# A change to a kernel

A Trainium2 kernel in Tile. Each change is traced through the code before it is run; then its result is given, and at the end why.

## The inputs

From the reference program:

~~~python
D_MODEL = 1024
BATCH = 1
SEQ = 1024
DEPTH = 2
DEC_BATCH = 1
DEC_SEQ = 32
PAST_LEN = 128
CHUNK = 64
N_META = 16
Q_BLOCK = 128
SCAN_BLOCK = 64
EPS = 1e-6
L2_EPS = 1e-6
GROUP_W = D_MODEL // 4
MIX_W = 4 * GROUP_W
A_HEADS = 4
A_NOPE = 64
A_ROPE = 32
A_V = GROUP_W // A_HEADS
A_QRANK = 192
A_KVRANK = 128
A_SCALE = (A_NOPE + A_ROPE) ** -0.5
ROPE_BASE = 10000.0
B_HEADS = 4
B_HD = GROUP_W // B_HEADS
B_W_LORA = 64
B_A_LORA = 64
B_G_LORA = 128
B_GN_EPS = 64e-5
C_HEADS = 4
C_P = GROUP_W // C_HEADS
C_GROUPS = 2
C_N = 64
C_CONV = 4
C_CONV_CH = GROUP_W + 2 * C_GROUPS * C_N
D_HEADS = 4
D_DK = GROUP_W // D_HEADS
D_DV = GROUP_W // D_HEADS
D_CONV = 4
D_CONV_CH = 3 * GROUP_W
D_FF = 2816
FFN_CONV = 3
A_COLS = A_QRANK + A_KVRANK + A_ROPE
B_COLS = 3 * GROUP_W + B_W_LORA + B_A_LORA + B_G_LORA
C_COLS = GROUP_W + C_CONV_CH + C_HEADS
D_COLS = D_CONV_CH + GROUP_W + 2 * D_HEADS
IN_COLS = A_COLS + B_COLS + C_COLS + D_COLS
_first_inputs = setup_inputs
~~~

The reference program's inputs, by name, type and shape:

~~~text
x_prompt: float32 [1, 1024, 1024]
x_sample: float32 [1, 32, 1024]
cache_mla_ckv: float32 [2, 1, 128, 128]
cache_mla_krope: float32 [2, 1, 128, 32]
state_rwkv: float32 [2, 1, 4, 64, 64]
state_rwkv_shift: float32 [2, 1, 1024]
state_ssd: float32 [2, 1, 4, 64, 64]
state_ssd_conv: float32 [2, 1, 3, 512]
state_gdn: float32 [2, 1, 4, 64, 64]
state_gdn_conv: float32 [2, 1, 3, 768]
state_ffn_conv: float32 [2, 1, 2, 5632]
meta_tokens: float32 [16, 1024]
norm1_g: float32 [2, 1024]
w_in: float32 [2, 1024, 3180]
a_gq: float32 [2, 192]
a_wuq: float32 [2, 192, 384]
a_gkv: float32 [2, 128]
a_wuk: float32 [2, 128, 256]
a_wuv: float32 [2, 128, 256]
a_gout: float32 [2, 256]
b_mu: float32 [2, 1024]
b_w0: float32 [2, 256]
b_w2: float32 [2, 64, 256]
b_a0: float32 [2, 256]
b_a2: float32 [2, 64, 256]
b_g2: float32 [2, 128, 256]
b_kk: float32 [2, 256]
b_ka: float32 [2, 256]
b_rk: float32 [2, 4, 64]
b_gnw: float32 [2, 256]
b_gnb: float32 [2, 256]
c_convw: float32 [2, 4, 512]
c_convb: float32 [2, 512]
c_dtb: float32 [2, 4]
c_alog: float32 [2, 4]
c_d: float32 [2, 4]
c_gnorm: float32 [2, 256]
d_convw: float32 [2, 4, 768]
d_alog: float32 [2, 4]
d_dtb: float32 [2, 4]
d_gnorm: float32 [2, 64]
w_out: float32 [2, 1024, 1024]
norm2_g: float32 [2, 1024]
f_wup: float32 [2, 1024, 5632]
f_convw: float32 [2, 3, 5632]
f_wdown: float32 [2, 2816, 1024]
final_g: float32 [1024]
~~~

## The kernel

This version passes the check below. Parts that the changes do not touch are left out, as marked.

~~~python
import math
import numpy as np
import concourse.bass as bass
import concourse.tile as tile
from concourse import mybir
F32 = mybir.dt.float32
F32R = mybir.dt.float32r
AF = mybir.ActivationFunctionType
ALU = mybir.AluOpType
AX = mybir.AxisListType
PSUM = bass.MemoryType.PSUM
DRAM = bass.MemoryType.DRAM
P = 128
DM = 1024
KD = 8
DEPTH = 2
NS = 32
NM = 16
NPR = 1040
GX = 4
TX = NS + GX + NPR
XS = NS + GX
HS = 48
TH = HS + NPR
XBLK = [(0, 372), (372, 320), (692, 384)]
HBLK = [(0, 384), (384, 320), (704, 384)]
NBLK = 3
BATCH = [(0, 0, 3), (0, 3, 3), (1, 6, 3), (1, 9, 2), (2, 11, 3), (2, 14, 3)]
NSLOT = 17
DFF = 2816
NFF = 22
FG = [(3 * i, 3) for i in range(6)] + [(18, 2), (20, 2)]
NF = 5
RB = 0.4
RC = 2.0
RD = 0.0
HPO = 3000
SPB = 7
NFB = 1
NTB = 2
EPS = 1e-6
A_SCALE = 96 ** -0.5
DEC = math.exp(-0.5)
BIG = 2.0 ** 62
NEG = -1e30
SIDES = ("right", "left")
B_ORDER = [f"b{i}" for i in (6, 7, 0, 1, 2, 3, 4, 5)]
FIRST = B_ORDER[:NF]
_A, _B, _C, _D = 0, 352, 1376, 2148
CPERM = [64 * (2 * g + a) + d for a in range(2) for g in range(2) for d in range(64)]
# ... lines 51 to 68 left out
WIN = _win_cols()
WIN_ORDER = ["lat", "ql0", "mix"] + [f"b{i}" for i in range(8)] + [f"d{i}" for i in range(8)] + [f"c{i}" for i in range(6)]
WIN_IDX = {n: i for i, n in enumerate(WIN_ORDER)}
NWIN = len(WIN_ORDER)
_V = {}
# ... lines 74 to 80 left out
NV = _nv
_W = {}
# ... lines 83 to 86 left out
NW = _nw
_C0 = {}
_nc0 = 0
for _n, _k in (("ones", 128), ("cst", 8), ("ident", 128), ("blk", 128), ("mb", 256), ("mk", 256), ("mm", 128), ("sneg", 64),
               ("bd16", 64), ("m16", 64), ("i16", 256), ("scan", 256), ("selD", 256), ("selC", 256), ("selc", 12), ("perm", 32), ("oneh", 4)):
    _C0[_n] = (_nc0, _k)
    _nc0 += _k
NC0 = _nc0
def _consts():
    c = np.zeros((P, NC0), np.float32)
    def put(n, a):
        o, k = _C0[n]
        a = np.asarray(a, np.float32).reshape(a.shape[0], -1)
        assert a.shape[1] == k, (n, a.shape, k)
        c[:a.shape[0], o:o + k] = a
    put("ident", np.eye(128))
    b = np.kron(np.eye(2), np.ones((64, 64)))
    put("blk", b)
# ... lines 105 to 110 left out
    d2 = lambda x: np.concatenate([x, x], 0)
    put("mb", d2(np.concatenate([-strict * seg, incl * seg, -strict, incl], 1)))
    put("mk", d2(np.concatenate([strict * seg, incl * seg, strict, incl], 1)))
    put("mm", d2(np.concatenate([(1 - incl * seg) * NEG, (1 - incl) * NEG], 1)))
# ... lines 115 to 147 left out
def _rope_tables():
    half = 16
    inv = np.power(np.float32(10000.0), -np.arange(half, dtype=np.float32) / np.float32(half)).astype(np.float32)
    pos = np.zeros(TH, np.float32)
    pos[:NS] = 128 + np.arange(NS)
    pos[HS:] = np.arange(NPR) - NM
    ang = (pos[None, :] * inv[:, None]).astype(np.float32)
    cos, sin = np.cos(ang), np.sin(ang)
    c32 = np.concatenate([cos, cos], 0)
    s32 = np.concatenate([-sin, sin], 0)
    return np.stack([np.tile(c32, (4, 1)), np.tile(s32, (4, 1))], 1).astype(np.float32)
MPB = dict(u=9, U=3, v=2, i=4, w=9, w1=2, w2=1, w4=1, w5=1, xc=2, a0=1, ld=1, k=4, st=3)
MPD = dict(u=12, U=4, v=3, i=5, w=4, w1=2, w2=1, w4=1, w5=1, xc=2, ld=1, k=4, st=3)
PMB = dict(g="g", c="ch", i="i", t="b")
PMD = dict(g="d", c="e", i="i", t="d")
PMC = dict(g="e", c="e")
MPC = dict(u=12, v=3, w=2, ld=1, st=3)
PMA = dict(c="ch")
APB = dict(Q=3, nmx=3, st=3)
AQB = dict(araw=2, at=5)
ARB = dict(at=2, pt=3, oc=2)
class Net:
    def __init__(self, nc, tc, io):
        self.nc, self.tc, self.io = nc, tc, io
        self.pk = 0
        self.n = 0
        self.prev = {}
    def nm(self, s):
        self.n += 1
        return f"{s}_{self.n}"
    def cc(self, n, lo=0, k=None, p0=0, p1=P):
        o, kk = _C0[n]
        k = kk - lo if k is None else k
        return self.const[p0:p1, o + lo:o + lo + k]
    def vec(self, n, i, p0=0, p1=P):
        o, k = _V[n]
        return self.vecs[p0:p1, o + i:o + i + 1]
    def vecr(self, n):
        o, k = _V[n]
        return self.vecs[:, o:o + k]
    def wv(self, n, i, p0=0, p1=P):
        o, k = _W[n]
        return self.drv[p0:p1, o + i:o + i + 1]
    def wvr(self, n):
        o, k = _W[n]
        return self.drv[:, o:o + k]
    def one(self, p0=0, p1=P):
        return self.cc("cst", 0, 1, p0, p1)
    def act(self, out, in_, f, scale=1.0, bias=0.0):
        self.nc.scalar.activation(out, in_, f, bias=bias, scale=scale)
    def mm(self, out, lhsT, rhs, start=True, stop=True):
        self.nc.tensor.matmul(out, lhsT, rhs, start=start, stop=stop)
    def tt(self, out, a, b, op):
        self.nc.vector.tensor_tensor(out, a, b, op=op)
    def mul(self, out, a, b):
        self.nc.vector.tensor_tensor(out, a, b, op=ALU.mult)
    def stt(self, out, a, s, b, op0, op1):
        self.nc.vector.scalar_tensor_tensor(out, a, s, b, op0=op0, op1=op1)
    def ts(self, out, a, s1, s2=None, op0=ALU.mult, op1=None):
        if s2 is None:
            self.nc.vector.tensor_scalar(out, a, s1, None, op0=op0)
        else:
            self.nc.vector.tensor_scalar(out, a, s1, s2, op0=op0, op1=op1)
    def cp(self, out, in_):
        self.nc.vector.tensor_copy(out, in_)
    def acp(self, out, in_):
        self.nc.scalar.copy(out, in_)
    def dma(self, out, in_):
        self.nc.sync.dma_start(out=out, in_=in_)
    def rsqrt(self, out, in_, scale, eps, tmp):
        p0, p1 = 0, out.shape[0]
        self.act(tmp, in_, AF.Ln, scale=scale, bias=self.cc("cst", eps, 1, p0, p1))
        self.act(out, tmp, AF.Exp, scale=-0.5)
    def sigmoid_from_exp(self, out, e):
        self.ts(e, e, BIG, 1.0, ALU.min, ALU.add)
        self.act(e, e, AF.Ln)
        self.act(out, e, AF.Exp, scale=-1.0)
    def split(self, hi, lo, src, on_act=True, pool=False):
        if on_act:
            self.nc.scalar.copy(hi, src)
        else:
            self.nc.vector.tensor_copy(hi, src)
        (self.nc.gpsimd if pool else self.nc.vector).tensor_tensor(lo, src, hi.bitcast(F32), op=ALU.subtract)
    def load_w(self, src, n=1024, act_hi=True, pool=None):
        raw = self.wp.tile([P, 1024], F32, tag="wraw", name=self.nm("wraw"))
        if pool is None:
            hi = self.wp.tile([P, 1024], F32R, tag="whi", name=self.nm("whi"))
            lo = self.wp.tile([P, 1024], F32R, tag="wlo", name=self.nm("wlo"))
        else:
            hi = pool.tile([P, TX], F32R, tag="g", name=self.nm("gwh"))
            lo = pool.tile([P, TX], F32R, tag="g", name=self.nm("gwl"))
        self.dma(raw[:, :n], src)
        self.split(hi[:, :n], lo[:, :n], raw[:, :n], act_hi)
        return hi, lo
    def dense(self, ps, w, xs, c0, n, off=0, first=True, last=True):
        hi, lo = w
        nk = len(xs)
        for k, (xh, xl) in enumerate(xs):
            a, b = off + k * P, off + (k + 1) * P
            self.mm(ps, hi[:, a:b], xh[:, c0:c0 + n], start=first and k == 0, stop=False)
            self.mm(ps, hi[:, a:b], xl[:, c0:c0 + n], start=False, stop=False)
            self.mm(ps, lo[:, a:b], xh[:, c0:c0 + n], start=False, stop=last and k == nk - 1)
    def open_h(self, side):
        self.hp = self.new("hp", dict(h=16), side=side)
    def h_tiles(self):
        return [(self.hp.tile([P, TH], F32R, tag="h", name=self.nm("hh")),
                 self.hp.tile([P, TH], F32R, tag="h", name=self.nm("hl"))) for _ in range(KD)]
    def mean_sq(self, xt, c0, n):
        t = lambda tag: self.sp.tile([P, 384], F32, tag=tag, name=self.nm(tag))
        accs = []
        for e in range(2):
            acc = t("na")
            self.act(acc[:, :n], xt[4 * e][:, c0:c0 + n], AF.Square)
            accs.append(acc)
            for k in range(4 * e + 1, 4 * e + 4):
                sq = t("nt")
                self.act(sq[:, :n], xt[k][:, c0:c0 + n], AF.Square)
                (self.nc.vector, self.nc.gpsimd)[e].tensor_tensor(acc[:, :n], acc[:, :n], sq[:, :n], op=ALU.add)
        ps = self.pp.tile([P, 512], F32, tag="g", name=self.nm("nps"))
        for e in range(2):
            self.mm(ps[:, :n], self.cc("ones"), accs[e][:, :n], e == 0, e == 1)
        r = accs[0]
        self.rsqrt(r[:, :n], ps[:, :n], 1.0 / DM, 1, accs[1][:, :n])
        return r
    def norm(self, xt, g, hs, b, padded):
        c0, n = XBLK[b]
        r = self.mean_sq(xt, c0, n)
        for k in range(KD):
            t = self.sp.tile([P, 384], F32, tag="nt", name=self.nm("nt"))
            self.stt(t[:, :n], xt[k][:, c0:c0 + n], self.vec(g, k), r[:, :n], ALU.mult, ALU.mult)
            hi, lo = hs[k]
            if not padded:
                parts = [(0, n, c0)]
            elif b == 0:
                self.nc.gpsimd.memset(hi[:, NS:HS].bitcast(F32), 0.0)
                self.nc.gpsimd.memset(lo[:, NS:HS].bitcast(F32), 0.0)
                parts = [(0, NS, 0), (XS, n - XS, HS)]
            else:
                parts = [(0, n, HBLK[b][0])]
            for s0, m, d0 in parts:
                self.split(hi[:, d0:d0 + m], lo[:, d0:d0 + m], t[:, s0:s0 + m], pool=k % 2)
    def w_in(self, l, names, hs, done):
        for nme in names:
            f = self.w_in_tile(l, nme, hs, done)
            for b in range(NBLK):
                f(b)
                yield
    def w_in_tile(self, l, nme, hs, done, pool=None):
        with self.tc.high_priority(HPO):
            w = self.load_w(self.io["win"][l, WIN_IDX[nme]], pool=pool)
        def block(b):
            c0, n = HBLK[b]
            ps = self.pp.tile([P, 512], F32, tag="d", name=self.nm("dps"))
            self.dense(ps[:, :n], w, hs, c0, n)
            with self.tc.high_priority(HPO):
                done(nme, b, n, ps)
        return block
    def raw_tile(self, nme, b, n, ps, hist, h):
        rt = self.sp.tile([P, 388], F32, tag="s", name=self.nm("rt"))
        if b == 0:
            self.nc.gpsimd.tensor_copy(rt[:, 3 - h:3], hist)
        else:
            pn = HBLK[b - 1][1]
            self.nc.gpsimd.tensor_copy(rt[:, 3 - h:3], self.prev[nme][:, 3 + pn - h:3 + pn])
        self.acp(rt[:, 3:3 + n], ps[:, :n])
        self.prev[nme] = rt
        return rt
    def last_cols(self, rt, b, n, h, out_s, out_p):
        if b == 0:
            self.nc.gpsimd.tensor_copy(out_s, rt[:, 3 + NS - h:3 + NS])
        if b == NBLK - 1:
            self.nc.gpsimd.tensor_copy(out_p, rt[:, 3 + n - h:3 + n])
    def done_b(self, nme, b, n, ps):
        i = int(nme[1:])
        rt = self.raw_tile(nme, b, n, ps, self.vec("bsh", i), 1)
        o = self.sp.tile([P, 388], F32, tag="s", name=self.nm("po"))
        self.act(o[:, :n], ps[:, :n], AF.Identity, scale=self.wv("omu", i))
        self.stt(o[:, :n], rt[:, 2:2 + n], self.vec("mu", i), o[:, :n], ALU.mult, ALU.add)
        if b == 0:
            self.nc.gpsimd.memset(o[:, NS:HS], 0.0)
        self.last_cols(rt, b, n, 1, self.osh[:, 0, i:i + 1], self.osh[:, 1, i:i + 1])
        self.dma(self.bin[b][:, i, :n], o[:, :n])
    def silu_from(self, o, x, n):
        e = self.sp.tile([P, 388], F32, tag="s", name=self.nm("se"))
        self.act(e[:, :n], x, AF.Exp, scale=-1.0)
        self.sigmoid_from_exp(e[:, :n], e[:, :n])
        self.mul(o[:, :n], x, e[:, :n])
    def done_conv(self, nme, b, n, ps, i, hist, cw, bias, ocv, dst):
        o0, _ = _V[hist]
        rt = self.raw_tile(nme, b, n, ps, self.vecs[:, o0 + 3 * i:o0 + 3 * i + 3], 3)
        t = self.sp.tile([P, 388], F32, tag="s", name=self.nm("ct"))
        if bias is None:
            self.act(t[:, :n], ps[:, :n], AF.Identity, scale=self.vec(cw, 4 * i + 3))
        else:
            self.act(t[:, :n], ps[:, :n], AF.Identity, scale=self.vec(cw, 4 * i + 3), bias=self.vec(bias, i))
        for w in (2, 1, 0):
            self.stt(t[:, :n], rt[:, w:w + n], self.vec(cw, 4 * i + w), t[:, :n], ALU.mult, ALU.add)
        o = self.sp.tile([P, 388], F32, tag="s", name=self.nm("po"))
        self.silu_from(o, t[:, :n], n)
        if b == 0:
            self.nc.gpsimd.memset(o[:, NS:HS], 0.0)
        self.last_cols(rt, b, n, 3, ocv[:, 0, i, :], ocv[:, 1, i, :])
        self.dma(dst, o[:, :n])
    def done_z(self, b, n, ps, dst):
        o = self.sp.tile([P, 388], F32, tag="s", name=self.nm("po"))
        self.silu_from(o, ps[:, :n], n)
        self.dma(dst, o[:, :n])
    def done_d(self, nme, b, n, ps):
        i = int(nme[1:])
        dst = self.din[b][:, i, :n]
        if i < 6:
            self.done_conv(nme, b, n, ps, i, "dhist", "dcw", None, self.odc, dst)
        else:
            self.done_z(b, n, ps, dst)
    def done_c(self, nme, b, n, ps):
        i = int(nme[1:])
        dst = self.cin[b][:, i, :n]
        if i in (2, 3):
            self.done_z(b, n, ps, dst)
        else:
            self.done_conv(nme, b, n, ps, i if i < 2 else i - 2, "chist", "ccw", "ccb", self.occ, dst)
    def done_a(self, nme, b, n, ps):
        c0 = HBLK[b][0]
        i = ("lat", "ql0", "mix").index(nme)
        r = 96 if i == 2 else P
        t = self.sp.tile([P, 388], F32, tag="s", name=self.nm("pa"))
        self.acp(t[0:r, :n], ps[0:r, :n])
        if i == 2:
            self.cp(self.sm[96:108, c0:c0 + n], ps[96:108, :n])
            self.smalls(b)
        self.dma(self.ain[b][0:r, i, :n], t[0:r, :n])
    def smalls(self, b):
        c0, n = HBLK[b]
        tmp = self.sp.tile([P, 388], F32, tag="s", name=self.nm("sm2"))
        q = lambda t, i: t[32 * i:32 * i + 12]
        S = self.sm[:, c0:c0 + n]
        raw, sp, beta, cum = q(S, 3), q(S, 0), q(S, 1), q(S, 2)
        tmp = tmp[:, :n]
        self.act(q(tmp, 1), raw, AF.Exp, scale=-1.0)
        self.sigmoid_from_exp(beta, q(tmp, 1))
        self.act(q(tmp, 0), raw, AF.Identity, bias=self.vec("smb", 0, 96, 108))
        self.act(sp, q(tmp, 0), AF.Abs)
        self.act(sp, sp, AF.Exp, scale=-1.0)
        self.act(sp, sp, AF.Ln, bias=self.one(0, 12))
        self.stt(sp, q(tmp, 0), 0.0, sp, ALU.max, ALU.add)
        self.ts(q(tmp, 2), sp, self.wv("nal", 0, 0, 12))
        for bi, (blk, s0, ns) in enumerate(BATCH):
            if blk == b:
                w = 64 * ns
                cs = slice(64 * s0 - c0, 64 * s0 - c0 + w)
                self.nc.vector.tensor_tensor_scan(cum[:, cs], self.cc("scan", 0 if bi == 0 else 64, w, 64, 76),
                                                  q(tmp, 2)[:, cs], 0.0, op0=ALU.mult, op1=ALU.add)
        if b == 0:
            self.cols = self.smp.tile([P, NSLOT, 6], F32, tag="cols", name=self.nm("cols"))
        s0, ns = c0 // 64, n // 64
        for src, sel, c, k in ((self.sm[64:76], (64, 76), 0, 4), (self.sm[0:12], (0, 12), 4, 2)):
            ps = self.pp.tile([P, 512], F32, tag="e", name=self.nm("colp"))
            pv = ps[:, :ns * k].rearrange("p (s c) -> p s c", c=k)
            for half in range(2):
                for s in range(ns):
                    self.mm(pv[64 * half:64 * half + 64, s], src[:, 64 * (s0 + s):64 * (s0 + s) + 64],
                            self.cc("selc", 6 * half + c, k, *sel))
            self.cp(self.cols[:, s0:s0 + ns, c:c + k], pv)
    def attn_setup(self, l):
        a = self.ap
        t = lambda tag, shape, a=a: a.tile(shape, F32, tag=tag, name=self.nm(tag))
        q = self.aq
        self.wuq0 = t("wuq0", [P, 512], q)
        self.wuq1 = t("wuq1", [P, 512], q)
        self.wukv = t("wukv", [P, 512], q)
        self.dma(self.wuq0, self.io["wuq"][l, 0:128])
        self.dma(self.wuq1[0:64], self.io["wuq"][l, 128:192])
        self.dma(self.wukv, self.io["wukv"][l])
        self.K = t("K", [P, 4, 1200])
        self.V = t("V", [P, 11, 2, 192])
        self.nc.gpsimd.memset(self.V[:, :, :, 64:128], 1.0)
        self.Q = {}
        self.cn = t("cn", [P, TH], q)
        cckv = t("cckv", [P, 128], q)
        self.dma(cckv, self.io["cckv"][l])
        ckr = t("ckr", [P, 128], q)
        self.dma(ckr[64:96], self.io["ckr"][l])
        self.nc.gpsimd.memset(self.K[96:128], 0.0)
        self.nc.gpsimd.tensor_copy(self.K[96:100], self.cc("oneh", 0, 4, 96, 100).unsqueeze(2).to_broadcast([4, 4, 1200]))
        self.cp(self.K[64:96, :, NPR:NPR + 128], ckr[64:96].unsqueeze(1).to_broadcast([32, 4, 128]))
        self.k_nope(cckv, 0, 128, NPR)
        self.v_tile(cckv[:, 0:128], 128, 9)
    def k_nope(self, src, s0, n, dst):
        for p in range(2):
            ps = self.pp.tile([P, 512], F32, tag="g", name=self.nm("kps"))
            self.mm(ps[:, :n], self.wukv[:, 128 * p:128 * p + 128], src[:, s0:s0 + n])
            self.acp(self.K[0:64, 2 * p, dst:dst + n], ps[0:64, :n])
            self.acp(self.K[0:64, 2 * p + 1, dst:dst + n], ps[64:128, :n])
    def v_tile(self, src, n, i):
        ps = self.pp.tile([P, 512], F32, tag="g", name=self.nm("vps"))
        self.mm(ps[0:n, :256], src, self.wukv[:, 256:512])
        self.acp(self.V[0:n, i].rearrange("p r (b d) -> p r b d", b=3)[:, :, 0:3:2, :],
                 ps[0:n, :256].rearrange("p (r b d) -> p r b d", r=2, b=2))
    def attn_prep(self, l, b):
        c0, n = HBLK[b]
        t = lambda tag, shape=(P, 384): self.aq.tile(list(shape), F32, tag=tag, name=self.nm(tag))
        pg = lambda tag="g": self.pp.tile([P, 512], F32, tag=tag, name=self.nm("aps"))
        ql, mix = t("araw"), t("araw")
        self.dma(self.cn[:, c0:c0 + n], self.ain[b][:, 0, :n])
        self.dma(ql[:, :n], self.ain[b][:, 1, :n])
        self.dma(mix[0:96, :n], self.ain[b][0:96, 2, :n])
        rope = self.aq.tile([P, 2, 384], F32, tag="rope", name=self.nm("rope"))
        self.dma(rope[:, :, :n], self.io["rope"][:, :, c0:c0 + n])
        cos, sin = rope[:, 0, :n], rope[:, 1, :n]
        cn = self.cn[:, c0:c0 + n]
        sq = t("at")
        self.act(sq[:, :n], cn, AF.Square)
        ps = pg()
        self.mm(ps[:, :n], self.cc("ones"), sq[:, :n])
        r = t("at")
        self.rsqrt(r[:, :n], ps[:, :n], 1.0 / 128, 1, sq[:, :n])
        self.stt(cn, cn, self.vec("gkv", 0), r[:, :n], ALU.mult, ALU.mult)
        self.dma(self.io["o_ckv"][l][:, c0:c0 + n], cn)
        ps = pg()
        self.mm(ps[64:96, :n], self.cc("perm", 0, 32, 64, 96), mix[64:96, :n])
        kr = t("at")
        kr2 = t("at")
        self.mul(kr2[64:96, :n], ps[64:96, :n], sin[64:96])
        self.mul(kr[64:96, :n], mix[64:96, :n], cos[64:96])
        self.tt(kr[64:96, :n], kr[64:96, :n], kr2[64:96, :n], ALU.add)
        self.dma(self.io["o_kr"][l][:, c0:c0 + n], kr[64:96, :n])
        bc = lambda a, m: a.unsqueeze(1).to_broadcast([32, 4, m])
        if b == 0:
            self.nc.gpsimd.tensor_copy(self.K[64:96, :, NPR + 128:NPR + 160], bc(kr[64:96, 0:NS], NS))
            self.nc.gpsimd.tensor_copy(self.K[64:96, :, 0:n - HS], bc(kr[64:96, HS:n], n - HS))
            self.k_nope(self.cn, 0, NS, NPR + 128)
            self.k_nope(self.cn, HS, n - HS, 0)
            self.v_tile(self.cn[:, 0:NS], NS, 10)
            self.v_tile(self.cn[:, HS:64], NM, 0)
            self.v_tile(self.cn[:, 320:384], 64, 3)
        else:
            self.nc.gpsimd.tensor_copy(self.K[64:96, :, c0 - HS:c0 - HS + n], bc(kr[64:96, :n], n))
            self.k_nope(self.cn, c0, n, c0 - HS)
        for j in ((0, 1), (2, 3, 4), (5, 6, 7))[b]:
            self.v_tile(self.cn[:, 64 + 128 * j:192 + 128 * j], 128, 1 + j)
        sq0, sq1 = t("at"), t("at")
        self.act(sq0[:, :n], ql[:, :n], AF.Square)
        self.act(sq1[0:64, :n], mix[0:64, :n], AF.Square)
        ps = pg()
        self.mm(ps[:, :n], self.cc("ones"), sq0[:, :n], True, False)
        self.mm(ps[:, :n], self.cc("ones", p1=64), sq1[0:64, :n], False, True)
        r = t("at")
        self.act(sq0[:, :n], ps[:, :n], AF.Ln, scale=1.0 / 192, bias=self.cc("cst", 1, 1))
        self.act(r[:, :n], sq0[:, :n], AF.Exp, scale=-0.5)
        q0, q1 = t("at"), t("at")
        self.stt(q0[:, :n], ql[:, :n], self.vec("gq", 0), r[:, :n], ALU.mult, ALU.mult)
        self.stt(q1[0:64, :n], mix[0:64, :n], self.vec("gq", 1, 0, 64), r[0:64, :n], ALU.mult, ALU.mult)
        Q = self.Q[b] = self.ap.tile([P, 4, 384], F32, tag="Q", name=self.nm("Q"))
        self.nc.gpsimd.memset(Q[96:128], 0.0)
        rp = []
        for m in range(4):
            ps = pg()
            self.mm(ps[:, :n], self.wuq0[:, 128 * m:128 * m + 128], q0[:, :n], True, False)
            self.mm(ps[:, :n], self.wuq1[0:64, 128 * m:128 * m + 128], q1[0:64, :n], False, True)
            if m < 2:
                self.act(Q[0:64, 2 * m, :n], ps[0:64, :n], AF.Copy, scale=A_SCALE)
                self.act(Q[0:64, 2 * m + 1, :n], ps[64:128, :n], AF.Copy, scale=A_SCALE)
            else:
                u = t("at")
                self.stt(u[:, :n], ps[:, :n], A_SCALE, (cos, sin)[m - 2], ALU.mult, ALU.mult)
                rp.append(u)
        for h in range(4):
            H = slice(32 * h, 32 * h + 32)
            self.nc.gpsimd.tensor_tensor(Q[64:96, h, :n], rp[0][H, :n], rp[1][H, :n], op=ALU.add)
    def attn_geo(self, b):
        c0, n = HBLK[b]
        return (c0, n, 64, 0, n // 64 - 1) if b == 0 else (c0, n, 0, c0 // 64 - 1, n // 64)
    def attn_max(self, l, b):
        nc = self.nc
        c0, n, off, ch0, nch = self.attn_geo(b)
        t = lambda tag, shape: self.ap.tile(list(shape), F32, tag=tag, name=self.nm(tag))
        pg = lambda: self.ps("c")
        Q = self.Q[b]
        tiles = [("s", 0, 64, 0)] if b == 0 else []
        for i in range(0, nch, 2):
            m = min(2, nch - i)
            tiles.append(("p", off + 64 * i, 64 * m, ch0 + i + m - 1))
        for kind, q_0, nq, cl in tiles:
            nk = 160 if kind == "s" else NM + 64 * (cl + 1)
            npc = -(-nk // 512)
            step = -(-nk // (npc * 16)) * 16
            nmx = t("nmx", (P, 4, 3))
            for h in range(4):
                for i in range(npc):
                    k0, k1 = i * step, min(nk, (i + 1) * step)
                    ps = pg()
                    w = k1 - k0
                    if kind == "s":
                        self.mm(ps[0:32, :160], Q[0:96, h, 0:32], self.Kz(h, NPR, NPR + 160))
                        self.mm(ps[32:64, :NM], Q[0:96, h, 32:64], self.Kz(h, 0, NM))
                        nc.vector.memset(ps[32:64, NM:160], NEG)
                    else:
                        self.mm(ps[0:nq, :w], Q[:, h, q_0:q_0 + nq], self.Kz(h, k0, k1, P))
                        lo = max(nk - 64, k0)
                        if nq == 128 and lo < k1:
                            nc.vector.memset(ps[0:64, lo - k0:w], NEG)
                    nc.vector.tensor_reduce(nmx[0:nq, h, i:i + 1], ps[0:nq, :w], axis=AX.X, op=ALU.max, negate=True)
            M = nmx[0:nq, :, 0]
            if npc > 1:
                st = t("st", (P, 4))
                nc.vector.tensor_reduce(st[0:nq], nmx[0:nq, :, 0:npc], axis=AX.X, op=ALU.min)
                M = st[0:nq]
            ps = pg()
            self.mm(ps[96:100, :nq], M, self.cc("ident", 0, nq, 0, nq))
            self.cp(Q[96:100, :, q_0:q_0 + nq], ps[96:100, :nq].unsqueeze(1).to_broadcast([4, 4, nq]))
    def attn_out(self, l, b):
        nc = self.nc
        c0, n, off, ch0, nch = self.attn_geo(b)
        t = lambda tag: self.aq.tile([P, 384], F32, tag=tag, name=self.nm(tag))
        pg = lambda tag="g": self.pp.tile([P, 512], F32, tag=tag, name=self.nm("aps"))
        Q = self.Q.pop(b)
        oc = self.aq.tile([P, 2, 384], F32, tag="oc", name=self.nm("oc"))
        work = []
        if b == 0:
            work += [(NPR, 128, 9, 0, 32, 0, True, False), (NPR + 128, 32, 10, 0, 32, 0, False, True),
                     (0, NM, 0, 32, 32, 0, True, True)]
        cl = ch0 + nch - 1
        work.append((0, NM, 0, off, 64 * nch, 0, True, False))
        for j in range(cl // 2 + 1):
            qs = max(2 * j, ch0)
            kn = 128 if 2 * j + 1 <= cl else 64
            mask = 64 if (2 * j >= ch0 and kn == 128) else 0
            work.append((NM + 128 * j, kn, 1 + j, off + 64 * (qs - ch0), 64 * (cl + 1 - qs), mask, False, j == cl // 2))
        for h in range(4):
            p, hh = h // 2, h % 2
            D, S = slice(64 * hh, 64 * hh + 64), slice(64 - 64 * hh, 128 - 64 * hh)
            O = pg("c")
            for k0, kn, vt, q_0, nq, mask, start, stop in work:
                ps = pg()
                self.mm(ps[0:kn, :nq], self.Kz(h, k0, k0 + kn, P), Q[:, h, q_0:q_0 + nq])
                if mask:
                    nc.vector.memset(ps[64:128, 0:mask], NEG)
                pt = t("pt")
                self.act(pt[0:kn, :nq], ps[0:kn, :nq], AF.Exp)
                self.mm(O[:, q_0:q_0 + nq], self.V[0:kn, vt, p, 64 * hh:64 * hh + 128], pt[0:kn, :nq], start, stop)
            r = t("at")
            self.act(r[D, :n], O[S, :n], AF.Ln)
            self.act(r[D, :n], r[D, :n], AF.Exp, scale=-1.0)
            self.mul(oc[D, p, :n], O[D, :n], r[D, :n])
        sq = self.aq.tile([P, 2, 384], F32, tag="oc", name=self.nm("osq"))
        self.act(sq[:, :, :n], oc[:, :, :n], AF.Square)
        ps = pg()
        for p in range(2):
            self.mm(ps[:, :n], self.cc("ones"), sq[:, p, :n], p == 0, p == 1)
        r = t("at")
        self.rsqrt(r[:, :n], ps[:, :n], 1.0 / 256, 1, sq[:, 0, :n])
        for p in range(2):
            self.stt(oc[:, p, :n], oc[:, p, :n], self.vec("gout", p), r[:, :n], ALU.mult, ALU.mult)
        self.y_out(0, oc, c0, n)
    def Kz(self, h, k0, k1, rows=96):
        return self.K[0:rows, h, k0:k1]
    def y_out(self, grp, y, c0, n):
        dst = self.ybuf[grp]
        if c0 == 0:
            self.nc.gpsimd.memset(y[:, :, NS:XS], 0.0)
            self.dma(dst[:, :, 0:XS], y[:, :, 0:XS])
            self.dma(dst[:, :, XS:XS + n - HS], y[:, :, HS:n])
        else:
            self.dma(dst[:, :, c0 - HS + XS:c0 - HS + XS + n], y[:, :, 0:n])
    def u(self, s, shape=(P, 384)):
        return self.mp.tile(list(shape), F32, tag="u", name=self.nm(s))
    def v(self, s):
        return self.mp.tile([P, 384], F32, tag="v", name=self.nm(s))
    def U(self, s, shape):
        return self.mp.tile(list(shape), F32, tag="U", name=self.nm(s))
    def w(self, s, shape):
        return self.mp.tile(list(shape), F32, tag="w", name=self.nm(s))
    def iv(self, s):
        return self.mp.tile([P, 384], F32, tag="i", name=self.nm(s))
    def k(self, s):
        return self.mp.tile([P, 2, 64], F32, tag="k", name=self.nm(s))
    def st(self, s):
        return self.mp.tile([P, 2, 64], F32, tag="st", name=self.nm(s))
    def w2(self, s):
        return self.mp.tile([P, 256], F32, tag="w2", name=self.nm(s))
    def ps(self, tag, s="mps"):
        t = self.pm[tag]
        if len(t) > 1:
            self.pk = 1 - self.pk
            t = t[self.pk]
        return self.pp.tile([P, 512], F32, tag=t, name=self.nm(s))
    def head_sums(self, x, W, tag="g"):
        ps = self.ps(tag)
        v = ps[:, :2 * W].rearrange("p (a w) -> p a w", a=2)
        for p in range(2):
            self.mm(v[:, p], self.cc("blk"), x[:, p])
        return ps[:, :2 * W]
    def tok(self, src, n, s):
        ps = self.ps("g", s)
        v = ps[:, :128 * n].rearrange("p (a s d) -> p a s d", a=2, s=n)
        for p in range(2):
            for j in range(n):
                for h in range(2):
                    H = slice(64 * h, 64 * h + 64)
                    self.mm(v[H, p, j], src[H, p, 64 * j:64 * j + 64], self.cc("ident", 64 * h, 64, 64 * h, 64 * h + 64))
        return v
    def inv_base(self, LM, n):
# ... lines 650 to 652 left out
        L = LM.rearrange("p a s t d -> p (a s) t d")[:, :, 0, :]
# ... lines 654 to 657 left out
        Lc = self.mp.tile([P, 128], F32, tag="w1", name=self.nm("ivl"))
        lc = lambda t: t[:, :16 * q].rearrange("p (q c) -> p q c", c=16)
        nc.vector.tensor_reduce(lc(Lc), tmp[:, :64 * q].rearrange("p (q b c) -> p q c b", b=4, c=16), axis=AX.X, op=ALU.add)
        LB = self.w2("ivb")
        D = self.dp.tile([q, P, 16], F32, tag=f"ivd{self.pm['t']}{n}", name=self.nm("ivd"), bufs=4)
        self.dma(D.rearrange("q p c -> p q c"), lc(Lc))
        self.dma(LB[0:nb], D.rearrange("q (g r) c -> (q g) (r c)", r=16))
        XX = self.mp.tile([P, 2, 256], F32, tag="w4", name=self.nm("ivx"))
        X, XT = XX[:, 0], XX[:, 1]
        self.cp(X[0:nb], self.cc("i16", p1=nb))
        tm = self.mp.tile([P, 512], F32, tag="w5", name=self.nm("ivw"))
        def ap(t, off, dims):
            base = t[0:nb, off:off + 1]
            return bass.AP(base.tensor, base.offset, [list(base.ap[0])] + [list(d) for d in dims])
        for i in range(1, 8):
            o = ap(X, 16 * i, [(136, 2), (1, i)])
# ... lines 674 to 680 left out
        Pm = self.mp.tile([P, 128], F32, tag="w1", name=self.nm("ivp"))
# ... lines 682 to 686 left out
        D2 = self.dp.tile([2, q, P, 16], F32, tag=f"ive{self.pm['t']}{n}", name=self.nm("ive"), bufs=4)
        self.dma(D2.rearrange("i q (g r) c -> (q g) i (r c)", r=16), XX[0:nb])
        xc = self.mp.tile([P, 2, q, 16], F32, tag="xc", name=self.nm("ivc"))
        self.dma(xc.rearrange("p i q c -> p (i q) c"), D2.rearrange("i q p c -> p (i q) c"))
        return xc
    def inv_levels(self, LM, xc, n):
        q = 2 * n
        L = LM.rearrange("p a s t d -> p (a s) t d")[:, :, 0, :]
# ... lines 695 to 702 left out
        X, XT = full
        H = [slice(0, 64), slice(64, 128)]
        A = [slice(0, 32), slice(64, 96)]
        B = [slice(32, 64), slice(96, 128)]
        a, b = slice(0, 32), slice(32, 64)
        bank = lambda s: self.ps("i", s)[:, :64 * q].rearrange("p (q d) -> p q d", d=64)
        N = v(self.iv("ivn"))
# ... lines 710 to 714 left out
        Ps = v(self.iv("ivs"))
        self.acp(Ps, ps)
        yield
        ps = bank("ivQ")
# ... lines 719 to 736 left out
        for h in B:
            self.acp(Ps[h, :, a], ps[h, :, a])
        ps = bank("ivR")
        for i in range(q):
            for h in range(2):
                self.mm(ps[A[h], i, b], Ps[B[h], i, a], X2T[B[h], i, b])
        for h in A:
            self.acp(X2T[h, :, b], ps[h, :, b])
        yield
        return X2T.rearrange("p (a s) t -> p a s t", a=2)
    def b_setup(self, l):
        self.bw = self.mp.tile([P, 512], F32, tag="bw", name=self.nm("bw"))
        self.dma(self.bw, self.io["bw"][l])
        self.R = self.st("R")
        self.dma(self.R, self.io["s_rwkv"][l])
    def b_front(self, l, bi):
        nc = self.nc
        blk, s0, n = BATCH[bi]
        W = 64 * n
# ... lines 756 to 758 left out
        X = self.mp.tile([P, 8, 192], F32, tag="ld", name=self.nm("bx"))
# ... lines 760 to 785 left out
        gate = self.u("gate")
        self.acp(gate[:, :2 * W], gp[:, :2 * W])
        yield
        self.sigmoid_from_exp(sw[:, :2 * W], sw[:, :2 * W])
# ... lines 790 to 831 left out
        AR = self.U("AR", (P, 2, n, 2, 64))
# ... lines 833 to 844 left out
        if first:
            A0 = self.mp.tile([P, 2, 2, 64], F32, tag="a0", name=self.nm("A0"))
# ... lines 847 to 855 left out
        for src, dst, e in ((v, vt, 0), (f(be), bt, 1), (f(ka), kt, 0)):
            ps = self.tok(src, n, "tok")
            (self.cp if e else self.acp)(g4(dst), ps)
            yield
        vt, bt, kt = g4(vt), g4(bt), g4(kt)
        Lb, Lk = self.U("Lb", (P, 2, n, 2, 64)), self.U("Lk", (P, 2, n, 2, 64))
        for src, dst, mask in ((be, Lb, "mb"), (ka, Lk, "mk")):
            for p in range(2):
                ps = self.ps("g", "gram")
                pv = ps[:, :128 * n].rearrange("p (s x) -> p s x", s=n)
                for j in range(n):
                    for h in range(2):
                        H = slice(64 * h, 64 * h + 64)
# ... lines 869 to 879 left out
    def b_inv(self, l, bi, c):
        c["TT"] = yield from self.inv_levels(c["Lb"], c["xc"], BATCH[bi][2])
    def b_chain(self, l, bi, c):
        blk, s0, n = BATCH[bi]
        W = 64 * n
# ... lines 885 to 890 left out
        HS_ = [slice(0, 64), slice(64, 128)]
        R = self.R
# ... lines 893 to 895 left out
        for j in range(n):
# ... lines 897 to 902 left out
            for p in range(2):
                for h, H in enumerate(HS_):
                    self.mm(wv[H, p], Lk[H, p, j, 0], vt[H, p, j], True, False)
                for h, H in enumerate(HS_):
                    self.mm(wv[H, p], st[H, p, 0], Rin[H, p], False, True)
            Ws = self.k("Ws")
            self.cp(Ws, wv)
# ... lines 910 to 916 left out
            for si, (a0, a1) in enumerate(segs):
                sp_ = self.ps("c")
                sv = sp_[:, :128].rearrange("p (a d) -> p a d", a=2)
                for p in range(2):
                    for h, H in enumerate(HS_):
                        S = slice(64 * h + a0, 64 * h + a1)
                        self.mm(sv[H, p], kt[S, p, j], vt[S, p, j], True, False)
                    for h, H in enumerate(HS_):
                        S = slice(64 * h + a0, 64 * h + a1)
                        self.mm(sv[H, p], bt[S, p, j], Us[S, p], False, True)
                Rn = self.st("R")
                if si == 0:
# ... lines 929 to 933 left out
                R = Rn
# ... lines 935 to 937 left out
            for p in range(2):
                for h, H in enumerate(HS_):
                    self.mm(ov[H, p], vt[H, p, j], Lk[H, p, j, 1], True, False)
                for h, H in enumerate(HS_):
                    self.mm(ov[H, p], Us[H, p], Lb[H, p, j, 1], False, False)
                for h, H in enumerate(HS_):
                    self.mm(ov[H, p], Rin[H, p], st[H, p, 1], False, True)
            self.acp(o4[:, :, j], ov)
            yield
        self.R = R
# ... lines 948 to 962 left out
    def d_setup(self, l):
        self.S = self.st("S")
        self.dma(self.S, self.io["s_gdn"][l])
    def decays(self, sel, col, s0, n, first, strict):
        W = 64 * n
# ... lines 968 to 982 left out
        if strict:
            D = self.U("D", (P, 2, n, 2, 64))
# ... lines 985 to 987 left out
        else:
            D = self.u("D")
# ... lines 990 to 992 left out
        if first:
            for h in range(2):
                H = slice(64 * h, 64 * h + 32)
                self.cp(last[H, :, 0], inc[H, :, 0, 31])
        return Eg, D, last
    def mmb(self, n):
        return self.cc("mm", 64, 64).unsqueeze(1).unsqueeze(1).to_broadcast([P, 2, n, 64])
    def d_front(self, l, bi):
        nc = self.nc
        blk, s0, n = BATCH[bi]
        W = 64 * n
# ... lines 1004 to 1006 left out
        X = self.mp.tile([P, 6, 192], F32, tag="ld", name=self.nm("dx"))
# ... lines 1008 to 1012 left out
        W2 = slice(0, 2 * W)
        Eg, D, last = self.decays("selD", 0, s0, n, first, True)
        bp = self.ps("g", "bp")
        for p in range(2):
            self.mm(f(bp)[:, p], self.cc("selD", 128 * p, 128, 32, 44), self.sm[32:44, c0:c0 + W])
        KQ = self.U("KQ", (P, 2, n, 2, 64))
# ... lines 1019 to 1039 left out
        vt, kd = self.u("vt"), self.u("kd")
        self.acp(g4(vt), self.tok(f(Vb), n, "tok"))
        yield
        self.mul(g4(kd), self.tok(f(Kn), n, "tok"), last[:, :, 0:n].unsqueeze(3).to_broadcast([P, 2, n, 64]))
        vt, kd = g4(vt), g4(kd)
        yield
        L = self.U("L", (P, 2, n, 2, 64))
        for p in range(2):
            ps = self.ps("g", "gram")
            pv = ps[:, :128 * n].rearrange("p (s x) -> p s x", s=n)
            for j in range(n):
                for h in range(2):
                    H = slice(64 * h, 64 * h + 64)
# ... lines 1053 to 1057 left out
    def d_inv(self, l, bi, c):
        c["TT"] = yield from self.inv_levels(c["L"], c["xc"], BATCH[bi][2])
    def d_chain(self, l, bi, c):
        blk, s0, n = BATCH[bi]
        W = 64 * n
# ... lines 1063 to 1071 left out
        HS_ = [slice(0, 64), slice(64, 128)]
        S = self.S
        oc, sq = self.v("oc"), self.v("osq")
        for j in range(n):
# ... lines 1076 to 1088 left out
            Us = self.k("Us")
            self.acp(Us, uv)
            S0 = S
            for si, (a0, a1) in enumerate(segs):
                sp_ = self.ps("c")
                sv = sp_[:, :128].rearrange("p (a d) -> p a d", a=2)
                for p in range(2):
                    for h, H in enumerate(HS_):
                        R = slice(64 * h + a0, 64 * h + a1)
# ... lines 1098 to 1105 left out
                S = Sn
# ... lines 1107 to 1109 left out
            for p in range(2):
                for H in HS_:
                    self.mm(ov[H, p], Us[H, p], L[H, p, j, 1], True, False)
                for H in HS_:
                    self.mm(ov[H, p], S0[H, p], g4(Qg)[H, p, j], False, True)
            self.acp(g4(oc)[:, :, j], ov)
            yield
        self.S = S
# ... lines 1118 to 1126 left out
    def c_setup(self, l):
        self.T = self.st("T")
        self.dma(self.T, self.io["s_ssd"][l])
    def c_front(self, l, bi):
        nc = self.nc
        blk, s0, n = BATCH[bi]
        W = 64 * n
# ... lines 1134 to 1136 left out
        X = self.mp.tile([P, 6, 192], F32, tag="ld", name=self.nm("cx"))
# ... lines 1138 to 1142 left out
        HS_ = [slice(0, 64), slice(64, 128)]
# ... lines 1144 to 1153 left out
        M = self.u("M")
# ... lines 1155 to 1160 left out
        for j in range(n):
            for h, H in enumerate(HS_):
                self.mm(pv[H, j], Bm[H, 64 * j:64 * j + 64], self.cc("ident", 64 * h, 64, 64 * h, 64 * h + 64))
        self.acp(btv, pv)
        xd, xe = self.u("xd"), self.u("xe")
        dt = self.cols[:, s0:s0 + n, 4:6].rearrange("p s a -> p a s").unsqueeze(3).to_broadcast([P, 2, n, 64])
# ... lines 1167 to 1169 left out
    def c_inv(self, l, bi, c):
        yield
    def c_chain(self, l, bi, c):
        blk, s0, n = BATCH[bi]
        W = 64 * n
# ... lines 1175 to 1180 left out
        HS_ = [slice(0, 64), slice(64, 128)]
        y, sq = self.v("y"), self.v("ysq")
        T = self.T
        for j in range(n):
# ... lines 1185 to 1187 left out
            for a in range(2):
                for H in HS_:
                    self.mm(yv[H, a], g4(xd)[H, a, j], g4(M)[H, a, j], True, False)
                for H in HS_:
                    self.mm(yv[H, a], T[H, a], f(Ce)[H, a, cs], False, True)
            self.acp(f(y)[:, :, cs], yv)
            T0 = T
            for si, (a0, a1) in enumerate(segs):
                sp_ = self.ps("c")
                sv = sp_[:, :128].rearrange("p (a d) -> p a d", a=2)
                for g in range(2):
                    R = slice(64 * g + a0, 64 * g + a1)
# ... lines 1200 to 1207 left out
                T = Tn
# ... lines 1209 to 1240 left out
    def under(self, steps, mp, pm):
        while True:
            keep = self.mp, self.pm
            self.mp, self.pm = mp, pm
            try:
                next(steps)
            except StopIteration:
                return
            finally:
                self.mp, self.pm = keep
            yield
    def mix(self, steps, fill, rate):
        a = 0.0
        for _ in steps:
            a += rate
            while a >= 1:
                next(fill, None)
                a -= 1
    def y_tiles(self, groups, b):
        c0, n = XBLK[b]
        ys = []
        for grp in groups:
            for p in range(2):
                raw = self.sp.tile([P, 388], F32, tag="s", name=self.nm("yr"))
                hi, lo = (self.pw.tile([P, 384], F32R, tag=t, name=self.nm(t)) for t in ("yh", "yl"))
                self.dma(raw[:, :n], self.ybuf[grp][:, p, c0:c0 + n])
                self.split(hi[:, :n], lo[:, :n], raw[:, :n])
                ys.append((hi, lo))
        return ys
    def w_part(self, l, b, src, xt=None):
        c0, n = XBLK[b]
        ys = self.y_tiles((1, 2), b)
        for m in range(KD):
            if m % 2 == 0:
                w = self.load_w(self.io["wout"][l, m // 2, 0])
            ps = self.pp.tile([P, 512], F32, tag="h" if xt is None else "deih"[m % 4], name=self.nm("ops"))
            self.dense(ps[:, :n], w, ys, 0, n, m % 2 * 512)
            if xt is None:
                x = self.sp.tile([P, 388], F32, tag="s", name=self.nm("xp"))[:, :n]
# ... lines 1280 to 1286 left out
    def w_out(self, l, xdram, g, hs):
        xt = [self.fp.tile([P, TX], F32, tag=f"x{k}", name=self.nm("x")) for k in range(KD)]
        yd = [[self.fp.tile([P, TX], F32R, tag="g", name=self.nm("yd")) for _ in range(2)] for _ in range(2)]
# ... lines 1290 to 1293 left out
        for b in range(NBLK):
            c0, n = XBLK[b]
            for p in range(2):
                raw = self.sp.tile([P, 388], F32, tag="s", name=self.nm("yr"))
# ... lines 1298 to 1304 left out
        for b in range(NBLK):
# ... lines 1306 to 1308 left out
            for m in range(KD):
                ps = self.pp.tile([P, 512], F32, tag="dei"[m % 3], name=self.nm("ops"))
                w = ws[m // 2]
                self.dense(ps[:, :n], w, ya[b], 0, n, m % 2 * 512, True, False)
                self.dense(ps[:, :n], w, yd, c0, n, m % 2 * 512 + 256, False, True)
                self.tt(xt[m][:, c0:c0 + n], xt[m][:, c0:c0 + n], ps[:, :n], ALU.add)
            self.norm(xt, g, hs(), b, False)
        return xt
    def ffn(self, l, xt, hs, after):
# ... lines 1318 to 1322 left out
        def up(j):
            gh = self.fp.tile([P, TX], F32R, tag="g", name=self.nm("gh"))
            gl = self.fp.tile([P, TX], F32R, tag="g", name=self.nm("gl"))
# ... lines 1326 to 1328 left out
            for b in range(NBLK):
                c0, n = XBLK[b]
                cv = []
                for i in range(2):
                    i2 = 2 * j + i
                    ps = self.pp.tile([P, 512], F32, tag="dg"[b % 2], name=self.nm("ups"))
                    self.dense(ps[:, :n], ws[i], hs, c0, n)
                    rt = self.sp.tile([P, 388], F32, tag="s", name=self.nm("frt"))
# ... lines 1337 to 1341 left out
                    pr[i] = rt
                    self.acp(rt[:, 3:3 + n], ps[:, :n])
                    t = self.sp.tile([P, 388], F32, tag="s", name=self.nm("fct"))
                    self.act(t[:, :n], ps[:, :n], AF.Identity, scale=self.vecs[:, o0 + 3 * i2 + 2:o0 + 3 * i2 + 3])
# ... lines 1346 to 1359 left out
        def down(k0, kk, gi):
            xs = [gt.pop(k0 + i) for i in range(kk)]
            for m2 in range(4):
                w = self.load_w(io[f"wdn{kk}"][l, gi, m2], 2 * kk * P)
                for mi in range(2):
                    m = 2 * m2 + mi
                    for b in range(NBLK):
                        c0, n = XBLK[b]
                        ps = self.pp.tile([P, 512], F32, tag="d", name=self.nm("wps"))
                        self.dense(ps[:, :n], w, xs, c0, n, mi * kk * P)
                        self.tt(xt[m][:, c0:c0 + n], xt[m][:, c0:c0 + n], ps[:, :n], ALU.add)
        def last():
# ... lines 1372 to 1376 left out
            for b in range(NBLK):
                c0, n = XBLK[b]
                for m in range(KD):
                    ps = self.pp.tile([P, 512], F32, tag="dei"[m % 3], name=self.nm("wps"))
# ... lines 1381 to 1395 left out
    def exp_ln_table(self):
        ins = self.nc.scalar.preload_act_table_set("natural_log_exp_and_others")
        self.tc.keep_in_program_order(ins)
    def layer_setup(self, l):
        self.vecs = self.cp_.tile([P, NV], F32, tag="vecs", name=self.nm("vecs"))
        self.dma(self.vecs, self.io["vecs"][l])
        self.drv = self.cp_.tile([P, NW], F32, tag="drv", name=self.nm("drv"))
# ... lines 1403 to 1409 left out
        self.osh = self.smp.tile([P, 2, 8], F32, tag="osh", name=self.nm("osh"))
        self.odc = self.smp.tile([P, 2, 6, 3], F32, tag="odc", name=self.nm("odc"))
        self.occ = self.smp.tile([P, 2, 4, 3], F32, tag="occ", name=self.nm("occ"))
        self.ofc = self.smp.tile([P, 2, 44, 2], F32, tag="ofc", name=self.nm("ofc"))
        self.sm = self.smp.tile([P, TH], F32, tag="sm", name=self.nm("sm"))
        dt = lambda tag, shape: self.dp.tile(shape, F32, tag=tag, name=self.nm(tag))
# ... lines 1416 to 1420 left out
    def new(self, n, bufs, **k):
        return MultiPool(self.tc.alloc_tile_pool(name=self.nm(n), bufs=1, reuse_waits="tile", **k), bufs)
    def mixers(self, l, hs, xdram):
# ... lines 1424 to 1426 left out
        self.dma(self.io["o_shift"][l], self.osh)
        pb, pc = new("mb", MPB, side=sb), new("mc", MPC, side=sb)
        self.mp, self.pm = pb, PMB
        self.b_setup(l)
# ... lines 1431 to 1466 left out
        self.xpart = self.dp.tile([KD, P, TX], F32, tag="xpart", name=self.nm("xpart"))
# ... lines 1468 to 1476 left out
        def hs2():
            if not hs2.tiles:
                self.aq.release()
                self.ap.release()
                self.open_h(sb)
                hs2.tiles = self.h_tiles()
            return hs2.tiles
# ... lines 1484 to 1486 left out
    def first(self, l, hs, pool):
        fs = [self.w_in_tile(l, n, hs, self.done_b, pool if i > 1 else None)
              for i, n in enumerate(FIRST if pool else FIRST[:2])]
        return lambda b: [f(b) for f in fs]
    def begin(self, l, xt, xs=None, pool=None):
# ... lines 1492 to 1494 left out
        def block(b):
            c0, n = XBLK[b]
            if xs is not None:
                for k in range(KD):
                    self.dma(xs[k][:, c0:c0 + n], xt[k][:, c0:c0 + n])
            if b:
                f(b - 1)
            self.norm(xt, "g1", hs, b, True)
            if b == 2:
                f(2)
        return hs, block
    def run(self):
        nc, tc, io = self.nc, self.tc, self.io
        with tc.tile_pool(name="cp", bufs=1) as cp_, tc.tile_pool(name="wp", bufs=2) as wp, \
                tc.tile_pool(name="sp", bufs=1) as sp, tc.tile_pool(name="smp", bufs=1) as smp, \
                tc.tile_pool(name="dp", bufs=1, space=DRAM) as dp, tc.tile_pool(name="pp", bufs=1, space=PSUM) as pp:
            self.wp, self.sp, self.smp, self.dp = wp, MultiPool(sp, dict(s=SPB, na=2, nt=NTB)), smp, dp
            self.open_h(SIDES[0])
            self.cp_ = MultiPool(cp_, dict(vecs=2))
            self.pp = MultiPool(pp, dict(d=2, g=2, c=1, h=1, e=1, i=1))
            self.const = cp_.tile([P, NC0], F32, tag="const", name="const")
            nf = _C0["ident"][0]
            self.dma(self.const[:, :nf], io["const"][:, :nf])
            xdram = io["x"]
            xp = self.new("xp", dict(g=2 * len(FIRST) - 4), side=SIDES[1])
            xt = [xp.tile([P, TX], F32, tag=f"x{k}", name=self.nm("x")) for k in range(KD)]
            self.exp_ln_table()
            def load(b):
                c0, n = XBLK[b]
                for k in range(KD):
                    self.dma(xt[k][:, c0:c0 + n], xdram[k][:, c0:c0 + n])
# ... lines 1526 to 1533 left out
            for l in range(DEPTH):
                xt, h2 = self.mixers(l, hs, xdram)
                if l + 1 < DEPTH:
                    xdram = dp.tile([KD, P, TX], F32, tag="xspill", name="xspill")
                    box = []
                    def after():
                        h, f = self.begin(l + 1, xt, xdram)
                        box.append(h)
                        return f
# ... lines 1543 to 1549 left out
    def out_block(self, xt, b):
        c0, n = XBLK[b]
        r = self.mean_sq(xt, c0, n)
        for k in range(KD):
            t = self.sp.tile([P, 388], F32, tag="s", name=self.nm("yt"))
            self.stt(t[:, :n], xt[k][:, c0:c0 + n], self.vec("fin", k), r[:, :n], ALU.mult, ALU.mult)
            self.dma(self.io["o_y"][k][:, c0:c0 + n], t[:, :n])
class MultiPool:
    def __init__(self, pool, bufs):
        self.pool, self.bufs, self.release = pool, bufs, pool.release
    def tile(self, shape, dtype, tag, name):
        return self.pool.tile(shape, dtype, tag=tag, name=name, bufs=self.bufs.get(tag, 1))
_OUTS = {
# ... lines 1563 to 1567 left out
def _pack(i):
    f = lambda n: np.ascontiguousarray(i[n])
    A = {}
# ... lines 1571 to 1593 left out
    def put(n, a):
        o, k = _V[n]
        a = a.reshape(DEPTH, a.shape[1], -1)
        r = a.shape[1]
        if r % P:
            a = np.concatenate([a, np.zeros((DEPTH, P - r % P, a.shape[2]), np.float32)], 1)
        a = a.reshape(DEPTH, -1, P, a.shape[2]).transpose(0, 2, 1, 3).reshape(DEPTH, P, -1)
        assert a.shape[2] == k, (n, a.shape, k)
        v[:, :, o:o + k] = a
# ... lines 1603 to 1617 left out
    put("dgn", np.tile(f("d_gnorm"), (1, 2)))
# ... lines 1619 to 1661 left out
        cc = cv(o["o_cconv"][:, :, e], 3)[..., np.argsort(CPERM + list(range(256, 512)))]
        res[k] += [b, sh, c, cc, d, cv(o["o_dconv"][:, :, e], 3), fc]
    return tuple(np.ascontiguousarray(a) for a in [yp, ys] + res["p"] + res["s"])
def _build(nc, shapes):
    io = {n: nc.dram_tensor(n, s, F32, kind="ExternalInput").ap() for n, s in shapes.items()}
    for n, s in _OUTS.items():
        io[n] = nc.dram_tensor(n, s, F32, kind="ExternalOutput").ap()
    with tile.TileContext(nc) as tc:
        Net(nc, tc, io).run()
def kernel(**inputs):
    import concourse.bacc as bacc
    from concourse.bass_utils import run_bass_kernel_spmd
    arrays = _pack({k: np.asarray(a) for k, a in inputs.items()})
    nc = bacc.Bacc("TRN2", target_bir_lowering=False, num_devices=1)
    _build(nc, {n: a.shape for n, a in arrays.items()})
    r = run_bass_kernel_spmd(nc, [arrays], core_ids=[0])
    return _unpack(r.results[0])
~~~

## The check

Each version is built for the chip and then run in the instruction-level simulator with its race detector on. The run must end, and the outputs must be finite and agree with the reference within bounds. A version can fail by a data race, a semaphore race, a deadlock, NaN or inf, wrong values, a read of memory that it has not written, or a refusal by the build. The simulator fills memory that was never written with NaN and refuses most reads of bytes that still belong to an earlier tile. Tile gives a tile its slot at its first write; tiles of one tag take their slots in the order in which the code first writes them, while other ready work may be reordered; a deadlock over slots is found when the kernel is built.

## Change 1, to the kernel above

~~~diff
--- before.py
+++ after.py
@@ -422,6 +422,9 @@
         self.V = t("V", [P, 11, 2, 192])
         self.nc.gpsimd.memset(self.V[:, :, :, 64:128], 1.0)
         self.Q = {}
+        tps = self.pp.tile([P, 512], F32, tag="g", name=self.nm("tps"))
+        self.nc.tensor.matmul(tps[:, 0:128], self.cc("mb", 0, 128), self.cc("ident"), start=True, stop=True, is_transpose=True)
+        self.acp(self.V[:, 0, 0, 0:128], tps[:, 0:128])
         self.cn = t("cn", [P, TH], q)
         cckv = t("cckv", [P, 128], q)
         self.dma(cckv, self.io["cckv"][l])
~~~

### Trace

1. The diff has one hunk of three statements in `attn_setup`.
   - A new `tps` tile [128,512] F32 in PSUM, tag "g" (2 slots), one 2 KiB bank.
   - A transpose-flagged matmul into `tps[:, 0:128]` from `self.cc("mb", 0, 128)` and `self.cc("ident")`.
   - `self.acp(self.V[:, 0, 0, 0:128], tps[:, 0:128])`, which writes columns 0..127 of key tile 0, head pair 0, on all 128 partitions of V.

2. PSUM slot. `tps` rotates through tag "g" like the `kps` and `vps` tiles that follow. Its only reader is the `acp` three lines on, and it is released after that read. Nothing holds `tps` while waiting for a later "g" tile, so no slot cycle arises. The deadlock question closes at that `acp`.

3. Operand legality. "mb" has width 256 in `_C0`, so columns 0..127 are in range. "ident" has width 128. Both are SBUF F32 at partition 0, and the output is F32 [128,128], 512 bytes inside one bank. The Trainium skill's TensorE page allows a full 128×128 transpose to PSUM, formed as in.T @ identity. ScalarE may read PSUM and write SBUF. Legal.

4. Were the constants written? The first DMA covers `const[:, :nf]`, with `nf` at "ident". The load of the rest is in left-out lines of `run`. `attn_setup` itself already reads `oneh`, the last constant, for K, and `mb` lies before it. The load split is not printed, but nothing points to an unwritten read.

5. Ordering on V. The Pool memset `self.V[:, :, :, 64:128]` = 1.0 is written first. The `acp` overlaps it at [.,0,0,64:128], and Tile tracks that write after write across Pool and ScalarE. The later `v_tile` writes and the matmul reads are tracked too. No race is visible, and the transposed values land after the ones.

6. What do later writes restore? V index 0 is rewritten by `self.v_tile(self.cn[:, HS:64], NM, 0)`, n = 16. Its destination is `rearrange("p r (b d) -> p r b d", b=3)[:, :, 0:3:2, :]`, so b = 0 and b = 2: columns 0..63 and 128..191. Columns 64..127 (b = 1) are not written. Rows 0..15 of V[.,0,0,64:128] therefore keep the transposed mask. Columns 0..63 are harmlessly replaced in rows 0..15. Rows 16..127 of tile 0 are not read, since both tile-0 work items use kn = NM = 16.

7. Values held there. `put("mb", d2(np.concatenate([-strict * seg, incl * seg, -strict, incl], 1)))`: columns 0..63 hold -strict*seg, and `d2` repeats 64 rows. With out[k, 64+j] = mb[64+j, k], rows k = 0..15 give -(strict*seg)[j, k]. The lines defining strict and seg are left out. As strict and segment masks of 0 and 1, every entry is 0 or -1, never the former 1.

8. Who reads them? `attn_out`, h = 0: p = 0, hh = 0, weights `self.V[0:kn, vt, p, 0:128]`. O[0:64] is the value sum and O[64:128] the denominator, S = slice(64,128). For h = 1 the slice is 64:192, so S = slice(0,64) comes from the same columns. Heads 2 and 3 use p = 1 and keep the ones.

9. Block 0 by hand. The work list holds `(0, NM, 0, 32, 32, 0, True, True)`, query columns 32..63 with only vt = 0, started and stopped in one matmul. No other key tile adds to those columns: sample queries use 0..31, and later chunks begin at off = 64. The denominator in row j is sum over k = 0..15 of exp(score) times 0 or -1. It is zero or negative, where it was a positive sum of 16 exponentials.

10. Could the maximum subtraction save it? It only scales the exponentials; they remain nonnegative, with the largest near 1. Next come `self.act(r[D, :n], O[S, :n], AF.Ln)`, then Exp with scale -1. Ln of a negative gives NaN, and Ln of 0 gives -inf, whose exponential is inf. `self.mul(oc[D, p, :n], O[D, :n], r[D, :n])` carries it on.

11. Does padding discard it? `y_out` clears `y[:, :, NS:XS]`, columns 32..35, and copies HS:n, columns 48..383. Meta queries 48..63 survive into ybuf[0], and the `ones` matmul in `attn_out` spreads NaN over every row of those columns. They feed the output projection.

12. Other queries, such as column 64 onward, start with tile 0 too and then add real ones from later tiles. Their denominators lack the meta weight and are also wrong, possibly still positive. If the transpose flag selected the other orientation, incl*seg would sit there instead: finite 0 or 1 entries, a wrong-value fault. The stated in.T form with `lhsT` as data supports step 7.

13. Weighing: slots, operands and ordering close. The surviving overwrite of the ones columns is certain on every schedule. It reaches Ln with nonpositive inputs before any output comparison. The forecast is NaN or inf on the way, with wrong finite values as the lesser alternative.

Verdict before the run: it produces NaN or inf (chance of passing: 2 in 100).

### Result

The version produced NaN or inf.

~~~text
NonfiniteError: dt.float32@aps_1718_9004_set+32768:[[512, 64], [1, 384]]_acted has 766 nan elements, 3.116861979166667%
~~~

## Trying a fix

Steps 9 and 10 found this. The 64 by 384 result named `aps`, offset 32768 = 64 * 512, fits Ln of `O[64:128, :n]` for head 0, with 766 NaN. The ones must be the last write to columns 64..127; moving the memset keeps the whole transpose and copy.

~~~diff
--- before.py
+++ after.py
@@ -421,9 +421,9 @@
         self.K = t("K", [P, 4, 1200])
         self.V = t("V", [P, 11, 2, 192])
-        self.nc.gpsimd.memset(self.V[:, :, :, 64:128], 1.0)
         self.Q = {}
         tps = self.pp.tile([P, 512], F32, tag="g", name=self.nm("tps"))
         self.nc.tensor.matmul(tps[:, 0:128], self.cc("mb", 0, 128), self.cc("ident"), start=True, stop=True, is_transpose=True)
         self.acp(self.V[:, 0, 0, 0:128], tps[:, 0:128])
+        self.nc.gpsimd.memset(self.V[:, :, :, 64:128], 1.0)
         self.cn = t("cn", [P, TH], q)
         cckv = t("cckv", [P, 128], q)
~~~

The memset now follows the copy, and Tile orders the overlapping writes, so both heads of pair 0 sum against ones again. `v_tile` replaces columns 0..63 in the 16 rows that are read. The new wait of Pool on ScalarE, and the copy becoming the first write of V, could disturb slot waits, but the failing version already had the copy wait for V while `tps` held its slot. A pass is likely. Chance of passing: 94 in 100.

The patched version passed the check.

The run confirms that restoring the ones after the copy cures the fault; the patched version was not run on a chip. The ones have to be the last write to columns 64..127 only in the rows that are read, which are rows 0..15 for tile 0. A copy narrowed to columns 0..63 would meet that as well. The patch makes Pool's memset wait for ScalarE, and the copied mask in columns 64..127 is overwritten. The rest of the copy was never read.

## Why change 1 failed

The deciding rule comes from the code's arithmetic: columns 64..127 of V form the softmax denominator of heads 0 and 1, so they have to hold ones in every row that is read. Before the change the memset was their only write, because the slice `0:3:2` in `v_tile` skips the middle block. Which entries of the mask are negative rests on the left-out definition of `strict`. A chip would compute the same wrong denominators (not run).

The trace in hindsight. The forecast was right, and for the right cause. Steps 6, 8 and 9 decided it.

One slip: step 2 says "the `acp` three lines on"; it is two lines below the `tps` allocation. Step 12 also calls the other orientation a wrong-value fault because its entries are finite. That does not follow: a column whose 16 entries are all 0 gives Ln of 0, which step 10 itself takes to inf. Whether such a column exists rests on the left-out definitions of `incl` and `seg`.

Step 7 took the masks as 0 and 1, and step 4 took the constant load, from left-out lines. The result settles step 12's doubt: NaN from Ln needs negative sums, so the negative mask did reach the denominator, not the nonnegative `incl * seg`. It also shows the check stopping at the Ln, before the spread through `ones` and the output projection in step 11. The patched version still makes the transpose and the copy, and its pass agrees with steps 2 to 5, which found no fault in slots, operands, constants or ordering.

To carry over. When a change writes into a tile that holds constants beside data, list which columns later writes restore and which reads use the rest. A ones block that forms a denominator ahead of Ln must survive in every row read.
